# A change to a kernel

A Trainium2 kernel in raw Bass. Each change is traced through the code before it is run; then its result is given, and at the end why.

## The inputs

From the reference program:

~~~python
D_MODEL = 1024
BATCH = 1
SEQ = 512
DEPTH = 4
N_MIXERS = 3
N_HEADS = 16
HEAD_DIM = 64
Q_DIM = N_HEADS * HEAD_DIM
N_KV_HEADS = 4
GQA_GROUP = N_HEADS // N_KV_HEADS
WINDOW = 128
BLOCK = 128
GMLP_WIDTH = D_MODEL
GMLP_CHUNK = 128
GMLP_GROUPS = 8
GMLP_GROUP_DIM = GMLP_WIDTH // GMLP_GROUPS
KV_RANK = 128
IDX_HEADS = 8
IDX_DIM = 64
TOPK_MAX = 256
REL_BUCKETS = 32
REL_MAX_DIST = 128
D_FF = 2816
CONV_WIDTH = 3
EPS = 1e-6
SWA_IN = (N_HEADS + 2 * N_KV_HEADS) * HEAD_DIM
DSA_SPLITS = (Q_DIM, Q_DIM + KV_RANK, Q_DIM + KV_RANK + IDX_HEADS * IDX_DIM, Q_DIM + KV_RANK + IDX_HEADS * IDX_DIM + IDX_DIM)
DSA_IN = DSA_SPLITS[3] + IDX_HEADS
kernel_name = 'hybrid_swa_gmlp_dsa_convffn'
~~~

The reference program's inputs, by name, type and shape:

~~~text
x: float32 [1, 512, 1024]
rel_bias: float32 [32, 16]
l0_norm_pre_mix: float32 [1024]
l0_norm_post_mix: float32 [1024]
l0_attn_w_in: float32 [1024, 1536]
l0_attn_sinks: float32 [16]
l0_attn_w_out: float32 [1024, 1024]
l0_norm_pre_ffn: float32 [1024]
l0_norm_post_ffn: float32 [1024]
l0_ffn_w_up: float32 [1024, 5632]
l0_ffn_conv_w: float32 [3, 5632]
l0_ffn_conv_b: float32 [5632]
l0_ffn_w_down: float32 [2816, 1024]
l1_norm_pre_mix: float32 [1024]
l1_norm_post_mix: float32 [1024]
l1_gmlp_w_in: float32 [1024, 2048]
l1_gmlp_ln_g: float32 [1024]
l1_gmlp_ln_b: float32 [1024]
l1_gmlp_w_s: float32 [8, 128, 128]
l1_gmlp_b_s: float32 [8, 128]
l1_gmlp_w_out: float32 [1024, 1024]
l1_norm_pre_ffn: float32 [1024]
l1_norm_post_ffn: float32 [1024]
l1_ffn_w_up: float32 [1024, 5632]
l1_ffn_conv_w: float32 [3, 5632]
l1_ffn_conv_b: float32 [5632]
l1_ffn_w_down: float32 [2816, 1024]
l2_norm_pre_mix: float32 [1024]
l2_norm_post_mix: float32 [1024]
l2_dsa_w_in: float32 [1024, 1736]
l2_dsa_kv_norm: float32 [128]
l2_dsa_kidx_norm: float32 [64]
l2_dsa_w_uk: float32 [128, 16, 64]
l2_dsa_w_uv: float32 [128, 16, 64]
l2_dsa_w_out: float32 [1024, 1024]
l2_norm_pre_ffn: float32 [1024]
l2_norm_post_ffn: float32 [1024]
l2_ffn_w_up: float32 [1024, 5632]
l2_ffn_conv_w: float32 [3, 5632]
l2_ffn_conv_b: float32 [5632]
l2_ffn_w_down: float32 [2816, 1024]
l3_norm_pre_mix: float32 [1024]
l3_norm_post_mix: float32 [1024]
l3_attn_w_in: float32 [1024, 1536]
l3_attn_sinks: float32 [16]
l3_attn_w_out: float32 [1024, 1024]
l3_norm_pre_ffn: float32 [1024]
l3_norm_post_ffn: float32 [1024]
l3_ffn_w_up: float32 [1024, 5632]
l3_ffn_conv_w: float32 [3, 5632]
l3_ffn_conv_b: float32 [5632]
l3_ffn_w_down: float32 [2816, 1024]
~~~

## The kernel

This version passes the check below. Parts that the changes do not touch are left out, as marked.

~~~python
import math
from contextlib import ExitStack
import numpy as np
import concourse.bass as bass
from concourse import mybir
P = 128
D = 1024
SEQ = 512
DEPTH = 4
KT = D // P
TT = SEQ // P
HEADS = 16
HD = 64
KV_HEADS = 4
PAIRS = HEADS // 2
FF = 2816
FFT = FF // P
GROUPS = 8
IDX_HEADS = 8
TOPK = 128
BUCKETS = 32
MAX_DIST = 128
EPS = 1e-6
RING = 4
RAW = 2
AHEAD = RING
KINDS = [i % 3 for i in range(DEPTH)]
IN_SLABS = {0: 12, 1: 16, 2: 16}
OUT_SLABS = D // P
UP_SLABS = 2 * FFT
LAYER_SLABS = [IN_SLABS[k] + OUT_SLABS + UP_SLABS + FFT for k in KINDS]
BASE = [sum(LAYER_SLABS[:i]) for i in range(DEPTH)]
SLABS = sum(LAYER_SLABS)
UNITS = PAIRS * TT
ATT = {0: 0, 2: 1, 3: 2}
MASKED = -1.0e30
FUTURE = -1.0e38
TAKEN = -3.0e38
REV = 384
def bucket_rows():
    dist = np.maximum(255 - np.arange(REV), 0)
    exact = BUCKETS // 2
    df = np.maximum(dist, 1).astype(np.float32)
    large = exact + (np.log(df / np.float32(exact)) / np.float32(math.log(MAX_DIST / exact))
                     * np.float32(BUCKETS - exact)).astype(np.int32)
    bucket = np.where(dist < exact, dist, np.minimum(large, BUCKETS - 1))
    return (np.arange(BUCKETS)[:, None] == bucket[None, :]).astype(np.float32)
def build(nc, slabs, x_in, gains, conv, sinks, rel_bias, onehot, wsT, ln_g, ln_b, b_s, kv_g, kidx_g, out):
    f32, f32r, bf16 = mybir.dt.float32, mybir.dt.float32r, mybir.dt.bfloat16
    ALU = mybir.AluOpType
    ACT = mybir.ActivationFunctionType
    AX = mybir.AxisListType
    bias_dram = nc.dram_tensor("bias_dram", [P, HEADS, 2 * P], f32, kind="Internal").ap()
    bias_rows = nc.dram_tensor("bias_rows", [HEADS, REV], f32, kind="Internal").ap()
    with ExitStack() as ctx:
        def sb(name, shape, dt=f32):
            return ctx.enter_context(nc.sbuf_tensor(name, shape, dt))
        def sem(name):
            return ctx.enter_context(nc.semaphore(name))
# ... lines 60 to 62 left out
        x = sb("x", [P, TT, D])
        h_hi = sb("h_hi", [P, KT, SEQ], f32r)
        h_lo = sb("h_lo", [P, KT, SEQ], f32r)
        act = sb("act", [P, 24, SEQ])
        a_hi = sb("a_hi", [P, 2, SEQ], f32r)
        a_lo = sb("a_lo", [P, 2, SEQ], f32r)
        vbuf = sb("vbuf", [P, TT, D])
        work = sb("work", [P, 4, D])
        bias = sb("bias", [P, HEADS, 2 * P])
        g_post = sb("g_post", [P, D])
# ... lines 73 to 75 left out
        halves = sb("halves", [P, 2, P])
        mask = sb("mask", [P, TT - 1, SEQ], bf16)
        ident = sb("ident", [P, P])
        ident16 = sb("ident16", [P, P], bf16)
        sink_sb = sb("sink_sb", [P, 2, HEADS])
        nsink = sb("nsink", [P, 2, HEADS])
        kv_gain = sb("kv_gain", [P, P])
        kidx_gain = sb("kidx_gain", [P, HD])
        rb_sb = sb("rb_sb", [BUCKETS, HEADS])
        ss = sb("ss", [P, 16])
# ... lines 86 to 100 left out
        ps = ctx.enter_context(nc.psum_tensor("ps", [P, 8, SEQ], f32))
# ... lines 102 to 130 left out
        xn_made = sem("xn_made")
        xn_T = sem("xn_T")
        h_hi_made = sem("h_hi_made")
        h_made = sem("h_made")
        tap2 = sem("tap2")
        tap1 = sem("tap1")
        tap0 = sem("tap0")
        silu_done = sem("silu_done")
        gated = sem("gated")
        a_hi_made = sem("a_hi_made")
        a_made = sem("a_made")
        kv_ready = sem("kv_ready")
        q_ev = sem("q_ev")
        q_staged = sem("q_staged")
        s_done = sem("s_done")
        s_added = sem("s_added")
        s_max = sem("s_max")
        negm_made = sem("negm_made")
        sm_ready = sem("sm_ready")
        p_made = sem("p_made")
        pT_done = sem("pT_done")
        pT_ev0 = sem("pT_ev0")
        pT_ev1 = sem("pT_ev1")
        dsum_made = sem("dsum_made")
        rden_made = sem("rden_made")
        o_done = sem("o_done")
        o_ev = sem("o_ev")
        oT_done = sem("oT_done")
        oT_ev = sem("oT_ev")
        v_ev = sem("v_ev")
        bn1 = sem("bn1")
        bn2 = sem("bn2")
        bn_ms = sem("bn_ms")
        bn_rt = sem("bn_rt")
        bn_r = sem("bn_r")
        ln1 = sem("ln1")
        ln2 = sem("ln2")
        ln_done = sem("ln_done")
        ws_masked = sem("ws_masked")
        u_ev = sem("u_ev")
        mix_done = sem("mix_done")
        mix_b = sem("mix_b")
        mix_u = sem("mix_u")
        ix_ss = sem("ix_ss")
# ... lines 175 to 192 left out
        K_AT, Q_AT, QI_AT, SC_AT, KI_AT = 8, 16, 0, 4, 7
        WS = act[:, 8:10, :].rearrange("p a (g t) -> p (a g) t", t=P)
        LNG = act[:, 10:12, :]
        LNB = act[:, 12:14, :]
        BS = act[:, 14:16, :].rearrange("p a (g t) -> p (a g) t", t=P)
        U_AT = 16
        EXTRA = 5
        def two(ap):
            return ap.rearrange("p (a b) -> p a b", a=2)
        def toks(t):
            return slice(t * P, (t + 1) * P)
        def lagged(i, j, lag):
            j -= lag
            if j < 0:
                if isinstance(i, int) and i == 0:
                    return None
                return i - 1, j + 2 * TT
            return i, j
        def unit_no(a, i, j):
            return 2 * TT * i + (UNITS * a + j)
        def keys(kind, b):
            return list(range(b + 1)) if kind == 2 else [t for t in (b - 1, b) if t >= 0]
        BODIES = PAIRS // 2
        block = ctx.enter_context(nc.Block())
        @block.sync
        def _(sp):
            for r in range(RAW):
                sp.dma_start(raw[:, r, :], slabs[r]).then_inc(raw_in[r], 16)
            with sp.Fori(1, SLABS // RAW) as i:
                for r in range(RAW):
                    sp.wait_ge(lo_made, RAW * i + (r - RAW + 1))
                    sp.dma_start(raw[:, r, :], slabs[RAW * i + r]).then_inc(raw_in[r], 16)
            sp.wait_ge(out_done, 16 * TT)
        @block.gpsimd
        def _(pool):
            pool.memset(ident[:, :], 0.0).then_inc(consts_made, 1)
            pool.memset(ident16[:, :], 0.0).then_inc(consts_made, 1)
            pool.wait_ge(consts_made, 2)
            for m in (ident, ident16):
                pool.affine_select(out=m[:, :], in_=m[:, :], compare_op=ALU.not_equal, fill=1.0, base=0,
                                   pattern=[[-1, P]], channel_multiplier=1).then_inc(consts_made, 1)
            def mask_bias(a, kind):
                pool.wait_ge(bias_in, 16 * (a + 1))
                cur = bias[:, :, P:2 * P]
                pool.affine_select(out=cur, in_=cur, compare_op=ALU.is_ge, fill=MASKED, base=0,
                                   pattern=[[0, HEADS], [-1, P]], channel_multiplier=1).then_inc(bias_ready, 1)
                prev = bias[:, :, 0:P]
                if kind == 0:
                    pool.wait_ge(bias_ready, BIAS_READY[a] - 1)
                    pool.affine_select(out=prev, in_=prev, compare_op=ALU.is_gt, fill=MASKED, base=0,
                                       pattern=[[0, HEADS], [1, P]], channel_multiplier=-1).then_inc(bias_ready, 1)
            def stage_queries(a):
                pool.wait_ge(halves_made, 1)
                pool.wait_ge(q_ev, PAIRS * (a + 1))
                def body(i, first):
                    for j in range(2 * TT):
                        b = j % TT
                        if not (first and j < TT):
                            pool.wait_ge(s_done, unit_no(a, i, j) - TT + 1)
                        pool.wait_ge(halves_made, 1)
                        pool.tensor_tensor(q_stage[:, b, :, :],
                                           act[:, 2 * i + (Q_AT + j // TT), toks(b)].unsqueeze(1).to_broadcast([P, 2, P]),
                                           halves[:, :, :], ALU.mult).then_inc(q_staged, 1)
# ... lines 256 to 274 left out
        def _(sc):
            def split_hi(c, i=0):
                if isinstance(i, int) and c + 4 * i >= SLABS:
                    return
                sc.wait_ge(raw_in[c % RAW], 32 * i + 16 * (c // RAW + 1))
                if not (isinstance(i, int) and c + 4 * i < RING):
                    sc.wait_ge(w_used, 4 * i + (c - RING + 1))
                sc.activation(w_hi[:, c % RING, :], raw[:, c % RAW, :], ACT.Copy).then_inc(hi_made, 1)
            def load_gains(k):
                if k > 0:
                    sc.wait_ge(xn_made, TT * k)
                    sc.dma_start(g_post[:, :], gains[2 * k - 1].partition_broadcast(P)).then_inc(gains_in, 16)
                if k < 2 * DEPTH:
                    sc.dma_start(g_pre[:, :], gains[2 * k].partition_broadcast(P)).then_inc(gains_in, 16)
            def make_bias(part):
                if part == 0:
                    sc.wait_ge(rows_sb, 1)
                    sc.dma_start(bias_rows, act[0:HEADS, 1, 0:REV]).then_inc(rows_out, 16)
                elif part == 1:
                    sc.wait_ge(rows_out, 16)
                    rows = bass.AP(bias_rows.tensor, P - 1, [[REV, HEADS], [-1, P], [1, 2 * P]])
                    sc.dma_start(bias_dram.rearrange("q h s -> h q s"), rows).then_inc(rows_out, 16)
                else:
                    sc.wait_ge(rows_out, 32)
                    load_bias()
            def load_bias():
                sc.dma_start(bias[:, :, :], bias_dram).then_inc(bias_in, 16)
            def norms(k, n):
                post, pre = k > 0, k < 2 * DEPTH
                def sq_post(t):
                    if t < TT - 1:
                        sc.wait_ge(m_done, (TT - 1) * (k - 1) + t + 1)
                    else:
                        sc.wait_ge(w_used, n)
                    if t == 2 and pre:
                        sc.wait_ge(pre_ss, TT * k + 2)
                    elif t > 0:
                        sc.wait_ge(post_ss, TT * (k - 1) + t)
                    sc.activation(two(work[:, 1, :]), ps[:, 2 * t:2 * t + 2, :], ACT.Square,
                                  accum_out=ss[:, t:t + 1]).then_inc(post_ss, 1)
                def root_post(t):
                    sc.wait_ge(post_ms, TT * (k - 1) + t + 1)
                    sc.activation(rt[:, t:t + 1], ms[:, t:t + 1], ACT.Sqrt).then_inc(post_rt, 1)
                def sq_pre(t):
                    if post:
                        sc.wait_ge(x_new, TT * (k - 1) + t + 1)
                    else:
                        sc.wait_ge(x_loaded[t], 16)
                    if post and t in (0, 2):
                        sc.wait_ge(post_ss, TT * (k - 1) + t + 2)
                    elif t > 0:
                        sc.wait_ge(pre_ss, TT * k + t)
                    sc.activation(work[:, 1, :], x[:, t, :], ACT.Square,
                                  accum_out=ss[:, 4 + t:5 + t]).then_inc(pre_ss, 1)
                def root_pre(t):
                    sc.wait_ge(pre_ms, TT * k + t + 1)
                    sc.activation(rt[:, 4 + t:5 + t], ms[:, 4 + t:5 + t], ACT.Sqrt).then_inc(pre_rt, 1)
                def hi(t):
                    sc.wait_ge(xn_T, TT * k + t + 1)
                    sc.activation(h_hi[:, :, toks(t)], ps[:, 2 * t:2 * t + 2, :].rearrange(
                        "p a (k t) -> p (a k) t", t=P), ACT.Copy).then_inc(h_hi_made, 1)
                def store(t):
                    sc.wait_ge(x_new, TT * (k - 1) + t + 1)
                    sc.dma_start(out[0, toks(t), :], x[:, t, :]).then_inc(out_done, 16)
                for t in (0, 2):
# ... lines 340 to 361 left out
                    if pre:
                        sq_pre(t + 1)
                        root_pre(t + 1)
                    if not pre:
                        store(t)
                        store(t + 1)
                if pre:
                    if not post:
                        hi(2)
                    hi(3)
            def down(n0, tiles, ready, r0, first=False):
                def a_part(c, i=0):
                    sc.wait_ge(ready, 4 * i + (r0 + c + 1))
                    if not (isinstance(i, int) and 4 * i + c < 2):
                        sc.wait_ge(w_used, 4 * i + (n0 + c - 1))
                    sc.wait_ge(consts_in, 16 * EXTRA)
                    sc.activation(a_hi[:, c % 2, :], act[:, 4 * i + c, :], ACT.Copy).then_inc(a_hi_made, 1)
                if first:
                    a_part(0)
                    a_part(1)
                    return
                loops = (tiles - 2) // 4 if n0 + tiles < SLABS else (tiles - AHEAD) // 4
                if loops < 2:
                    loops = 0
                if loops:
                    with sc.Fori(0, loops) as i:
                        for j in range(4):
                            a_part(j + 2, i)
                            split_hi(n0 + j + AHEAD, i)
                for c in range(4 * loops, tiles - 2):
                    a_part(c + 2)
                    split_hi(n0 + c + AHEAD)
            def attention(L):
                a, kind = ATT[L], KINDS[L]
                def evac_pT(i, j):
                    u, b, par = unit_no(a, i, j), j % TT, j % 2
                    w = len(keys(kind, b)) * P
                    sc.wait_ge(pT_done, u + 1)
                    if not (isinstance(i, int) and i == 0 and j < 2):
                        sc.wait_ge(o_done, u - 1)
                    sc.activation(work[:, 2 + par, 0:w], ps[:, 4, 0:w], ACT.Copy).then_inc(pT_ev0, 1)
                def exps(i, j):
                    u, b, par = unit_no(a, i, j), j % TT, j % 2
                    w = len(keys(kind, b)) * P
                    sc.wait_ge(sm_ready, u + 1)
                    for e in range(2):
                        s = work[:, par, e * SEQ:e * SEQ + w]
                        last = sc.activation(s, s, ACT.Exp, bias=negm[:, par, e:e + 1],
                                             accum_out=den[:, par, e:e + 1])
                    if kind == 0:
                        last = sc.activation(es[:, par, :], es_in[:, par, :], ACT.Exp)
                    last.then_inc(p_made, 1)
                def evac_oT(i, j):
                    u = unit_no(a, i, j)
                    sc.wait_ge(oT_done, u + 1)
                    sc.wait_ge(consts_in, 16 * EXTRA)
                    sc.activation(act[:, 2 * i + j // TT, :], ps[:, 7, :], ACT.Copy).then_inc(oT_ev, 1)
                def step(i, j, fresh=True):
                    if (v := lagged(i, j, 2)) and (fresh or j < 2):
                        evac_pT(*v)
                    if fresh:
                        exps(i, j)
                    if (v := lagged(i, j, 4)) and v[1] % TT == TT - 1:
                        evac_oT(*v)
                for j in range(2 * TT):
# ... lines 427 to 431 left out
                for j in range(4):
                    step(BODIES, j, fresh=False)
            def swa_in(L):
                n, a = BASE[L], ATT[L]
                for c in range(4):
                    split_hi(n + c + AHEAD)
                for m in range(PAIRS):
                    sc.wait_ge(w_used, n + 4 + m + 1)
                    sc.activation(act[:, Q_AT + m, :], ps[:, 4 + m % 4, :], ACT.Copy, scale=HD ** -0.5).then_inc(q_ev, 1)
                    split_hi(n + 4 + m + AHEAD)
                    if L == 0 and m < 3:
                        make_bias(m)
# ... lines 444 to 460 left out
            def dsa_in(L):
# ... lines 462 to 464 left out
                for t in range(TT):
                    sc.activation(work[:, 1, toks(t)], pin[:, t, 0:P], ACT.Square, accum_out=ss[:, 8 + t:9 + t])
                for t in range(TT):
                    last = sc.activation(work[:, 1, SEQ + HD * t:SEQ + HD * t + HD], pin[:, t, P:P + HD], ACT.Square,
                                         accum_out=ss[:, 12 + t:13 + t])
                last.then_inc(ix_ss, 1)
# ... lines 471 to 474 left out
                for m in range(IDX_HEADS // 2):
                    sc.wait_ge(w_used, n + 2 + m + 1)
                    sc.activation(act[:, QI_AT + m, :], ps[:, 2 + m, :], ACT.Copy).then_inc(qi_ev, 1)
                    split_hi(n + 2 + m + AHEAD)
                sc.wait_ge(ix_T, 1)
                sc.activation(a_hi[:, 0, :], ps[:, 6, :], ACT.Copy).then_inc(c_hi_made, 1)
                for r in range((TT - 1) * IDX_HEADS):
                    w = (r // IDX_HEADS + 2) * P
                    sc.wait_ge(isc_mm, r + 1)
                    if r >= 2:
                        sc.wait_ge(isc_sum, r - 1)
                    sc.activation(work[:, 1, SEQ * (r % 2):SEQ * (r % 2) + w], ps[:, 4 + r % 4, 0:w],
                                  ACT.Relu).then_inc(isc_relu, 1)
                for o in range(16):
                    if o % 8 == 7:
                        sc.wait_ge(w_used, n + 6 + o // 8 + 1)
                    else:
                        sc.wait_ge(kvp_mm, o // 8 * 7 + o % 8 + 1)
                    dst = act[:, K_AT + o, :] if o < 8 else vbuf[:, (o - 8) // 2, (o % 2) * SEQ:(o % 2 + 1) * SEQ]
                    sc.activation(dst, ps[:, o % 4, :], ACT.Copy).then_inc(kvp_ev, 1)
                    if o % 8 == 7:
                        split_hi(n + 6 + o // 8 + AHEAD)
                for m in range(PAIRS):
                    sc.wait_ge(w_used, n + 8 + m + 1)
                    sc.activation(act[:, Q_AT + m, :], ps[:, 4 + m % 4, :], ACT.Copy, scale=HD ** -0.5).then_inc(q_ev, 1)
                    split_hi(n + 8 + m + AHEAD)
            def ffn_up(L, n0):
                def pair(c, i=0):
                    par = c % 2
                    n = 4 * i + (n0 + 2 * c)
                    for e in range(2):
                        sc.wait_ge(w_used, n + e + 1)
                        if not e and not (isinstance(i, int) and i == 0):
                            sc.wait_ge(gated, 2 * i + (FFT * L + c - 1))
                        sc.wait_ge(consts_in, 16 * EXTRA)
# ... lines 510 to 513 left out
                    sc.wait_ge(tap0, 4 * i + (UP_SLABS * L + 2 * c + 1))
                    sc.activation(work[:, par, 0:SEQ], work[:, par, 0:SEQ], ACT.Silu).then_inc(silu_done, 1)
                    split_hi(n0 + 2 * c + 1 + AHEAD, i)
                for c in range(2):
# ... lines 518 to 565 left out
        def _(ve):
            def split_lo(c, i=0):
                if isinstance(i, int) and c + 4 * i >= SLABS:
                    return
                ve.wait_ge(hi_made, 4 * i + (c + 1))
                ve.tensor_tensor(w_lo[:, c % RING, :], raw[:, c % RAW, :], w_hi[:, c % RING, :].bitcast(f32),
                                 ALU.subtract).then_inc(lo_made, 1)
            def norms(k, n):
# ... lines 574 to 579 left out
                def ms_post(t):
                    ve.wait_ge(post_ss, p0 + t + 1)
                    ve.tensor_scalar(ms[:, t:t + 1], ss[:, t:t + 1], 1.0 / D, EPS, ALU.mult, ALU.add).then_inc(post_ms, 1)
                def add(t):
                    ve.wait_ge(post_rt, p0 + t + 1)
                    ve.reciprocal(rinv[:, t:t + 1], rt[:, t:t + 1]).then_inc(post_r, 1)
                    ve.wait_ge(post_r, p0 + t + 1)
                    ve.scalar_tensor_tensor(two(work[:, 0, :]), ps[:, 2 * t:2 * t + 2, :], rinv[:, t:t + 1],
                                            two(g_post[:, :]), ALU.mult, ALU.mult).then_inc(post_y, 1)
                    ve.wait_ge(post_y, p0 + t + 1)
                    ve.tensor_tensor(x[:, t, :], x[:, t, :], work[:, 0, :], ALU.add).then_inc(x_new, 1)
                def ms_pre(t):
                    ve.wait_ge(pre_ss, q0 + t + 1)
                    ve.tensor_scalar(ms[:, 4 + t:5 + t], ss[:, 4 + t:5 + t], 1.0 / D, EPS,
                                     ALU.mult, ALU.add).then_inc(pre_ms, 1)
                def norm(t):
                    ve.wait_ge(pre_rt, q0 + t + 1)
                    ve.reciprocal(rinv[:, 4 + t:5 + t], rt[:, 4 + t:5 + t]).then_inc(pre_r, 1)
                    ve.wait_ge(pre_r, q0 + t + 1)
                    ve.scalar_tensor_tensor(work[:, 2 + t % 2, :], x[:, t, :], rinv[:, 4 + t:5 + t], g_pre[:, :],
                                            ALU.mult, ALU.mult).then_inc(xn_made, 1)
                def lo(t):
                    ve.wait_ge(h_hi_made, q0 + t + 1)
                    ve.tensor_tensor(h_lo[:, :, toks(t)], ps[:, 2 * t:2 * t + 2, :].rearrange(
                        "p a (k t) -> p (a k) t", t=P), h_hi[:, :, toks(t)].bitcast(f32), ALU.subtract).then_inc(h_made, 1)
# ... lines 605 to 619 left out
                if post:
                    add(2)
                    ms_post(3)
                if not pre:
                    add(3)
                    return
                split_lo(n + 2)
                ms_pre(2)
# ... lines 628 to 633 left out
                norm(3)
                if not post:
                    lo(2)
                lo(3)
            def down(n0, tiles, a0, first=False):
                def a_part(c, i=0):
                    ve.wait_ge(a_hi_made, 4 * i + (a0 + c + 1))
                    ve.tensor_tensor(a_lo[:, c % 2, :], act[:, 4 * i + c, :], a_hi[:, c % 2, :].bitcast(f32),
                                     ALU.subtract).then_inc(a_made, 1)
                if first:
                    a_part(0)
                    a_part(1)
                    return
                loops = (tiles - 2) // 4 if n0 + tiles < SLABS else (tiles - AHEAD) // 4
                if loops < 2:
                    loops = 0
                if loops:
                    with ve.Fori(0, loops) as i:
                        for j in range(4):
                            a_part(j + 2, i)
                            split_lo(n0 + j + AHEAD, i)
                for c in range(4 * loops, tiles - 2):
                    a_part(c + 2)
                    split_lo(n0 + c + AHEAD)
            def attention(L):
                a, kind = ATT[L], KINDS[L]
                def add_bias(i, j):
                    u, b, par = unit_no(a, i, j), j % TT, j % 2
                    w = len(keys(kind, b)) * P
                    near = min(w, 2 * P)
                    tail = w - near
                    h = 4 * i + 2 * (j // TT)
                    s = work[:, par, :].rearrange("p (e c) -> p e c", e=2)
                    ve.wait_ge(s_done, u + 1)
                    if not (isinstance(i, int) and i == 0 and j < 2):
                        ve.wait_ge(pT_done, u - 1)
                    ve.wait_ge(bias_ready, BIAS_READY[a])
                    last = ve.tensor_tensor(s[:, :, tail:w], ps[:, 2 * par:2 * par + 2, tail:w],
                                            bias[:, bass.ds(h, 2), 2 * P - near:2 * P], ALU.add)
                    if tail:
                        last = ve.tensor_tensor(s[:, :, 0:tail], ps[:, 2 * par:2 * par + 2, 0:tail],
                                                bias[:, bass.ds(h, 2), 0:1].to_broadcast([P, 2, tail]), ALU.add)
                    last.then_inc(s_added, 1)
                def maxima(i, j):
                    u, b, par = unit_no(a, i, j), j % TT, j % 2
                    w = len(keys(kind, b)) * P
                    s = work[:, par, :].rearrange("p (e c) -> p e c", e=2)
                    ve.wait_ge(s_added, u + 1)
                    ve.tensor_reduce(mx[:, par, :], s[:, :, 0:w], AX.X, ALU.max).then_inc(s_max, 1)
                def negated(i, j):
                    u, par, h, w0 = unit_no(a, i, j), j % 2, 4 * i + 2 * (j // TT), a // 2
                    ve.wait_ge(s_max, u + 1)
                    if kind == 0:
                        ve.wait_ge(nsink_made, 1)
                        ve.scalar_tensor_tensor(negm[:, par, :], mx[:, par, :], -1.0, nsink[:, w0, bass.ds(h, 2)],
                                                ALU.mult, ALU.min).then_inc(negm_made, 1)
                    else:
                        ve.tensor_scalar(negm[:, par, :], mx[:, par, :], -1.0, None, ALU.mult).then_inc(sm_ready, 1)
                def sink_in(i, j):
                    par, h, w0 = j % 2, 4 * i + 2 * (j // TT), a // 2
                    ve.wait_ge(negm_made, unit_no(w0, i, j) + 1)
                    ve.tensor_tensor(es_in[:, par, :], negm[:, par, :], sink_sb[:, w0, bass.ds(h, 2)],
                                     ALU.add).then_inc(sm_ready, 1)
                def evac_pT(i, j):
                    u, b, par = unit_no(a, i, j), j % TT, j % 2
                    w = len(keys(kind, b)) * P
                    ve.wait_ge(pT_done, u + 1)
                    if not (isinstance(i, int) and i == 0 and j < 2):
                        ve.wait_ge(o_done, u - 1)
                    ve.tensor_copy(work[:, 2 + par, SEQ:SEQ + w], ps[:, 5, 0:w]).then_inc(pT_ev1, 1)
                def total(i, j):
                    u, par = unit_no(a, i, j), j % 2
                    ve.wait_ge(p_made, u + 1)
                    ve.tensor_tensor(dsum[:, par, :], den[:, par, :], es[:, par, :], ALU.add).then_inc(dsum_made, 1)
                def reciprocals(i, j):
                    u, par = unit_no(a, i, j), j % 2
                    if kind == 0:
                        ve.wait_ge(dsum_made, unit_no(a // 2, i, j) + 1)
                    else:
                        ve.wait_ge(p_made, u + 1)
                    if not (isinstance(i, int) and i == 0 and j < 2):
                        ve.wait_ge(o_ev, u - 1)
                    of = dsum if kind == 0 else den
                    ve.reciprocal(rden[:, par, :], of[:, par, :]).then_inc(rden_made, 1)
                def evac_o(i, j):
                    u, par = unit_no(a, i, j), j % 2
                    ve.wait_ge(o_done, u + 1)
                    ve.wait_ge(rden_made, u + 1)
                    if not (isinstance(i, int) and i == 0 and j < 2):
                        ve.wait_ge(oT_done, u - 1)
                    ve.tensor_tensor(o_sb[:, par, :].rearrange("p (e d) -> p e d", e=2),
                                     ps[:, 6, 0:P].rearrange("p (e d) -> p e d", e=2),
                                     rden[:, par, :].unsqueeze(2).to_broadcast([P, 2, HD]), ALU.mult).then_inc(o_ev, 1)
                def step(i, j, fresh=True):
                    one = lagged(i, j, 1) if fresh or j < 1 else None
                    two_ = lagged(i, j, 2) if fresh or j < 2 else None
                    three = lagged(i, j, 3) if fresh or j < 3 else None
                    if fresh:
                        add_bias(i, j)
                    if three:
                        evac_o(*three)
                    if fresh:
                        maxima(i, j)
                    if one and kind == 0:
                        total(*one)
                    if fresh:
                        negated(i, j)
                    if one:
                        reciprocals(*one)
                    if fresh and kind == 0:
                        sink_in(i, j)
                    if two_:
                        evac_pT(*two_)
                for j in range(2 * TT):
                    step(0, j)
                with ve.Fori(1, BODIES) as i:
                    for j in range(2 * TT):
                        step(i, j)
                down(BASE[L] + IN_SLABS[kind], OUT_SLABS, 30 * L, first=True)
                for j in range(3):
                    step(BODIES, j, fresh=False)
            def swa_in(L):
                n, a = BASE[L], ATT[L]
                for g in range(2):
                    ve.wait_ge(w_used, n + g + 1)
                    for e in range(2):
                        for half in range(2):
                            last = ve.tensor_copy(act[HD * half:HD * half + HD, K_AT + 2 * g + e, :],
                                                  ps[HD * e:HD * e + HD, g, :])
                    split_lo(n + g + AHEAD)
                ve.wait_ge(w_used, n + 4)
                ve.tensor_copy(vbuf[:, :, 0:256], ps[:, 2:4, :].rearrange("p a (t c) -> p (a t) c", c=256))\
                  .then_inc(kv_ready, 1)
                if L == 0:
                    ve.wait_ge(rows_mm, 1)
                    ve.tensor_copy(act[0:HEADS, 1, 0:REV], ps[0:HEADS, 7, 0:REV]).then_inc(rows_sb, 1)
                    ve.wait_ge(consts_in, 16 * EXTRA)
                    ve.tensor_scalar(nsink[:, :, :], sink_sb[:, :, :], -1.0, None, ALU.mult).then_inc(nsink_made, 1)
                split_lo(n + 2 + AHEAD)
                split_lo(n + 3 + AHEAD)
                for m in range(PAIRS):
                    split_lo(n + 4 + m + AHEAD)
            def gmlp_in(L):
# ... lines 777 to 781 left out
                for t in range(TT):
                    for q in range(2):
                        last = ve.bn_stats(bnst[:, t, q, :], vbuf[:, t, q * SEQ:(q + 1) * SEQ])
                last.then_inc(bn1, 1)
                ve.wait_ge(bn1, 1)
# ... lines 787 to 800 left out
                for t in range(TT):
                    ve.wait_ge(ln1, t + 1)
                    ve.tensor_tensor(two(vbuf[:, t, :]), two(vbuf[:, t, :]), LNG, ALU.mult).then_inc(ln2, 1)
                for t in range(TT):
                    ve.wait_ge(ln2, t + 1)
                    ve.tensor_tensor(two(vbuf[:, t, :]), two(vbuf[:, t, :]), LNB, ALU.add).then_inc(ln_done, 1)
                for g in range(4, GROUPS):
                    split_lo(n + 8 + g + AHEAD)
                for g in range(GROUPS):
                    tmp = work[:, 0, SEQ * (g % 2):SEQ * (g % 2) + SEQ]
                    ve.wait_ge(mix_done, g + 1)
                    ve.tensor_tensor(tmp.rearrange("p (n t) -> p n t", t=P),
# ... lines 813 to 819 left out
            def dsa_in(L):
                n, a = BASE[L], ATT[L]
                pin = ps[:, 0:2, :].rearrange("p a (t c) -> p (a t) c", c=256)
                cn = work[:, 0, 0:SEQ].rearrange("p (t c) -> p t c", c=P)
                kn = work[:, 0, SEQ:D].rearrange("p (t c) -> p t c", c=P)
                ve.wait_ge(ix_ss, 1)
                ve.tensor_scalar(ms[:, 8:12], ss[:, 8:12], 1.0 / P, EPS, ALU.mult, ALU.add)
                ve.tensor_scalar(ms[:, 12:16], ss[:, 12:16], 1.0 / HD, EPS, ALU.mult, ALU.add).then_inc(ix_ms, 1)
                ve.tensor_scalar(wi[:, :, :], pin[:, :, P + HD:P + HD + IDX_HEADS],
                                 IDX_HEADS ** -0.5 * HD ** -0.5, None, ALU.mult)
                ve.wait_ge(ix_rt, 1)
                ve.reciprocal(rinv[:, 8:16], rt[:, 8:16]).then_inc(ix_r, 1)
# ... lines 832 to 835 left out
                for t in range(TT):
                    for e in range(2):
                        last = ve.scalar_tensor_tensor(kn[:, t, HD * e:HD * e + HD], pin[:, t, P:P + HD],
                                                       rinv[:, 12 + t:13 + t], kidx_gain[:, :], ALU.mult, ALU.mult)
                last.then_inc(ix_n, 1)
# ... lines 841 to 846 left out
                for r in range((TT - 1) * IDX_HEADS):
                    b, h = r // IDX_HEADS + 1, r % IDX_HEADS
                    w = (b + 1) * P
                    score, relu = act[:, SC_AT + b - 1, 0:w], work[:, 1, SEQ * (r % 2):SEQ * (r % 2) + w]
                    ve.wait_ge(isc_relu, r + 1)
                    if h == 0:
                        ve.tensor_scalar(score, relu, wi[:, b, 0:1], None, ALU.mult).then_inc(isc_sum, 1)
                    else:
                        ve.wait_ge(isc_sum, r)
# ... lines 856 to 901 left out
            ve.memset(halves[0:HD, 0, :], 1.0)
            ve.memset(halves[HD:P, 1, :], 1.0).then_inc(halves_made, 1)
            split_lo(0)
            split_lo(1)
# ... lines 906 to 920 left out
        def _(pe):
            def forward(c, i, bank):
                s = c % RING
                pe.wait_ge(lo_made, 4 * i + (c + 1))
                for k in range(KT):
                    hi, lo = w_hi[:, s, k * P:(k + 1) * P], w_lo[:, s, k * P:(k + 1) * P]
                    pe.matmul(ps[:, bank, :], hi, h_hi[:, k, :], start=k == 0, stop=False)
                    pe.matmul(ps[:, bank, :], hi, h_lo[:, k, :], start=False, stop=False)
                    last = pe.matmul(ps[:, bank, :], lo, h_hi[:, k, :], start=False, stop=k == KT - 1)
                last.then_inc(w_used, 1)
            def forward_half(n, bank, half):
                s, two_tiles = n % RING, slice(half * 2 * P, (half + 1) * 2 * P)
                for k in range(KT):
                    hi, lo = w_hi[:, s, k * P:(k + 1) * P], w_lo[:, s, k * P:(k + 1) * P]
                    o = ps[:, bank, two_tiles]
                    pe.matmul(o, hi, h_hi[:, k, two_tiles], start=k == 0, stop=False)
                    pe.matmul(o, hi, h_lo[:, k, two_tiles], start=False, stop=False)
                    last = pe.matmul(o, lo, h_hi[:, k, two_tiles], start=False, stop=k == KT - 1)
                if half:
                    last.then_inc(w_used, 1)
            def forward_pair_tile(n, bank, t):
                s = n % RING
                o = ps[:, bank + t // 2, 256 * (t % 2):256 * (t % 2) + 256]
                for k in range(KT):
                    hi, lo = h_hi[:, k, toks(t)], h_lo[:, k, toks(t)]
                    whi, wlo = w_hi[:, s:s + 2, k * P:(k + 1) * P], w_lo[:, s:s + 2, k * P:(k + 1) * P]
                    pe.matmul(o, hi, whi, start=k == 0, stop=False)
                    pe.matmul(o, hi, wlo, start=False, stop=False)
                    last = pe.matmul(o, lo, whi, start=False, stop=k == KT - 1)
                if t == TT - 1:
                    last.then_inc(w_used, 2)
            def forward_pair(n, bank):
                pe.wait_ge(lo_made, n + 2)
                for t in range(TT):
                    forward_pair_tile(n, bank, t)
            def down(n0, tiles, a0, free):
                def block_of(c, i, t, first=False, final=False):
                    s = (n0 + c) % RING
                    hi, lo = a_hi[:, c % 2, toks(t)], a_lo[:, c % 2, toks(t)]
                    for a, w, begin, end in ((hi, w_hi, first, False), (hi, w_lo, False, False), (lo, w_hi, False, final)):
                        for half in range(2):
                            last = pe.matmul(ps[:, 2 * t + half, :], a, w[:, s, half * SEQ:(half + 1) * SEQ],
                                             start=begin, stop=end)
                    return last
                def arrived(c, i=0):
                    pe.wait_ge(a_made, 4 * i + (a0 + c + 1))
                    pe.wait_ge(lo_made, 4 * i + (n0 + c + 1))
                def tile(c, i=0):
                    arrived(c, i)
                    first = isinstance(i, int) and c + 4 * i == 0
                    for t in ((2, 3, 0, 1) if first else range(TT)):
                        if first and t in free:
                            pe.wait_ge(*free[t])
                        last = block_of(c, i, t, first=first)
                    last.then_inc(w_used, 1)
# ... lines 976 to 992 left out
            def norms_and(k, n, kinds):
                def transposes(t):
                    pe.wait_ge(xn_made, TT * k + t + 1)
                    for q in range(KT):
                        last = pe.transpose(ps[:, 2 * t + q // 4, (q % 4) * P:(q % 4 + 1) * P],
                                            work[:, 2 + t % 2, q * P:(q + 1) * P], ident[:, :])
                    last.then_inc(xn_T, 1)
                def part(g, half):
                    if kinds[g]:
                        forward_pair_tile(n + 2 * g, 2 * g, 2 * half)
                    else:
                        forward_half(n + 2 * g, 2 * g, half)
                    if g == 1 and half == 0:
                        transposes(2)
                    if kinds[g]:
                        forward_pair_tile(n + 2 * g, 2 * g, 2 * half + 1)
                    else:
                        forward_half(n + 2 * g + 1, 2 * g + 1, half)
                transposes(0)
                transposes(1)
                pe.wait_ge(lo_made, n + 2)
                pe.wait_ge(h_made, TT * k + 2)
                part(0, 0)
                pe.wait_ge(lo_made, n + 4)
                part(1, 0)
                transposes(3)
                pe.wait_ge(h_made, TT * k + 4)
                part(0, 1)
                part(1, 1)
            def attention(L):
                a, kind = ATT[L], KINDS[L]
                kv_there = (mask_made, TT - 1) if kind == 2 else (kv_ready, a // 2 + 1)
                def scores(i, j):
                    u, b, par = unit_no(a, i, j), j % TT, j % 2
                    t0, w = keys(kind, b)[0], len(keys(kind, b)) * P
                    kv = i if kind == 0 else 2 * i + j // TT
                    pe.wait_ge(q_staged, u + 1)
                    if not (isinstance(i, int) and i == 0 and j < 2):
                        pe.wait_ge(s_added, u - 1)
                    pe.wait_ge(*kv_there)
                    for e in range(2):
                        o = ps[:, 2 * par + e, 0:w]
                        masked = kind == 2 and b > 0
                        if masked:
                            pe.matmul(o, ident16[:, :], mask[:, b - 1, 0:w], start=True, stop=False)
                        last = pe.matmul(o, q_stage[:, b, e, :], act[:, kv + K_AT, t0 * P:t0 * P + w],
                                         start=not masked, stop=True)
                    last.then_inc(s_done, 1)
                def transposes(i, j):
                    u, b, par = unit_no(a, i, j), j % TT, j % 2
                    pe.wait_ge(p_made, u + 1)
                    if not (isinstance(i, int) and i == 0 and j < 1):
                        pe.wait_ge(pT_ev0, u)
                        pe.wait_ge(pT_ev1, u)
                    for e in range(2):
                        for t in range(len(keys(kind, b))):
                            last = pe.transpose(ps[:, 4 + e, toks(t)],
                                                work[:, par, e * SEQ + t * P:e * SEQ + (t + 1) * P], ident[:, :])
                    last.then_inc(pT_done, 1)
                def values(i, j):
                    u, b, par = unit_no(a, i, j), j % TT, j % 2
                    tiles = keys(kind, b)
                    pe.wait_ge(pT_ev0, u + 1)
                    pe.wait_ge(pT_ev1, u + 1)
                    if not (isinstance(i, int) and i == 0 and j < 1):
                        pe.wait_ge(o_ev, u)
                    pe.wait_ge(*kv_there)
                    for e in range(2):
                        col = HD * i if kind == 0 else 4 * HD * i + HD * (2 * (j // TT) + e)
                        for q, t in enumerate(tiles):
                            last = pe.matmul(ps[:, 6, HD * e:HD * e + HD],
                                             work[:, 2 + par, e * SEQ + q * P:e * SEQ + (q + 1) * P],
                                             vbuf[:, t, bass.ds(col, HD)], start=q == 0, stop=q == len(tiles) - 1)
                    last.then_inc(o_done, 1)
                def out_T(i, j):
                    u, b, par = unit_no(a, i, j), j % TT, j % 2
                    pe.wait_ge(o_ev, u + 1)
                    if b == 0 and not (isinstance(i, int) and i == 0 and j < TT):
                        pe.wait_ge(oT_ev, 2 * i + (PAIRS * a + j // TT))
                    pe.transpose(ps[:, 7, toks(b)], o_sb[:, par, :], ident[:, :]).then_inc(oT_done, 1)
                def step(i, j, fresh=True):
                    if fresh:
                        scores(i, j)
                    if (v := lagged(i, j, 2)) and (fresh or j < 2):
                        transposes(*v)
                    if (v := lagged(i, j, 3)) and (fresh or j < 3):
                        values(*v)
                    if (v := lagged(i, j, 4)) and (fresh or j < 4):
                        out_T(*v)
                for j in range(2 * TT):
                    step(0, j)
                with pe.Fori(1, BODIES) as i:
                    for j in range(2 * TT):
                        step(i, j)
                for j in range(4):
                    step(BODIES, j, fresh=False)
            def swa_in(L):
                n, a = BASE[L], ATT[L]
                if L == 0:
                    pe.wait_ge(rows_in, 32)
                    pe.matmul(ps[0:HEADS, 7, 0:REV], rb_sb[:, :], act[0:BUCKETS, 0, 0:REV], start=True, stop=True)\
                      .then_inc(rows_mm, 1)
                for m in range(PAIRS):
                    if L == 0 and m == 3:
                        pe.wait_ge(rows_sb, 1)
                    if m >= 4:
                        pe.wait_ge(q_ev, PAIRS * a + m - 3)
                    forward(n + 4 + m, 0, 4 + m % 4)
            def gmlp_in(L):
                n = BASE[L]
                def mix(g):
                    pe.wait_ge(ln_done, TT)
                    pe.wait_ge(ws_masked, 1)
                    if g >= 4:
                        pe.wait_ge(mix_b, g - 3)
                    for c in range(TT):
                        last = pe.matmul(ps[:, 4 + g % 4, toks(c)], vbuf[:, c, g * P:(g + 1) * P], WS[:, g, :],
                                         start=True, stop=True)
                    last.then_inc(mix_done, 1)
# ... lines 1112 to 1124 left out
            def dsa_in(L):
# ... lines 1126 to 1129 left out
                for part in range(2):
                    for t in range(TT):
                        last = pe.transpose(ps[:, 6 + part, toks(t)],
                                            work[:, 0, part * SEQ + t * P:part * SEQ + (t + 1) * P], ident[:, :])
                last.then_inc(ix_T, 1)
                pe.wait_ge(qi_ev, IDX_HEADS // 2)
                pe.wait_ge(c_made, 1)
                for r in range((TT - 1) * IDX_HEADS):
                    b, h = r // IDX_HEADS + 1, r % IDX_HEADS
                    e = HD * (h % 2)
                    if r >= 4:
                        pe.wait_ge(isc_relu, r - 3)
                    pe.matmul(ps[:, 4 + r % 4, 0:(b + 1) * P], act[e:e + HD, QI_AT + h // 2, toks(b)],
                              act[e:e + HD, KI_AT, 0:(b + 1) * P], start=True, stop=True).then_inc(isc_mm, 1)
                for o in range(16):
                    slab, m = n + 6 + o // 8, o % 8
# ... lines 1146 to 1154 left out
                    else:
                        cols = slice((m % 2) * SEQ, (m % 2 + 1) * SEQ)
                        parts = [(a_hi[:, 0, toks(m // 2)], w_hi[:, s, cols]), (a_hi[:, 0, toks(m // 2)], w_lo[:, s, cols]),
                                 (a_lo[:, 0, toks(m // 2)], w_hi[:, s, cols])]
# ... lines 1159 to 1169 left out
            def ffn_up(L, n0):
                def pair(c, i=0):
                    par = c % 2
                    pe.wait_ge(tap0, 4 * i + (UP_SLABS * L + 2 * c - 2))
                    forward(n0 + 2 * c, i, 2 * par)
                    forward(n0 + 2 * c + 1, i, 2 * par + 1)
                with pe.Fori(1, FFT // 2) as i:
                    for c in range(2):
                        pair(c, i)
# ... lines 1179 to 1197 left out
BIAS_READY = [2, 3, 5]
def lay_out(inputs):
    def forward(w):
        n = w.shape[1] // P
        return list(w.reshape(KT, P, n, P).transpose(2, 1, 0, 3).reshape(n, P, D))
    def down(w):
        return list(w.reshape(-1, P, D))
    get = {k: np.asarray(v) for k, v in inputs.items()}
    slabs = []
    for L, kind in enumerate(KINDS):
# ... lines 1208 to 1239 left out
def kernel(**inputs):
    import concourse.bacc as bacc
    from concourse.bass_utils import run_bass_kernel_spmd
    nc = bacc.Bacc("TRN2", target_bir_lowering=False, num_devices=1, dynamic_dma_scratch_size=8192)
    arrays = lay_out(inputs)
    args = [nc.dram_tensor(n, a.shape, mybir.dt.from_np(a.dtype), kind="ExternalInput").ap() for n, a in arrays.items()]
    out = nc.dram_tensor("out", (1, SEQ, D), mybir.dt.float32, kind="ExternalOutput").ap()
    build(nc, *args, out)
    r = run_bass_kernel_spmd(nc, [arrays], core_ids=[0])
    return r.results[0]["out"]
~~~

## The check

Each version is built for the chip and then run in the instruction-level simulator with its race detector on. The run must end, and the outputs must be finite and agree with the reference within bounds. A version can fail by a data race, a semaphore race, a deadlock, NaN or inf, wrong values, a read of memory that it has not written, or a refusal by the build. The simulator fills memory that was never written with NaN and refuses most reads of bytes that still belong to an earlier tile.

## Change 1, to the kernel above

~~~diff
--- before.py
+++ after.py
@@ -149,8 +149,7 @@
         sm_ready = sem("sm_ready")
         p_made = sem("p_made")
         pT_done = sem("pT_done")
-        pT_ev0 = sem("pT_ev0")
-        pT_ev1 = sem("pT_ev1")
+        pT_ev = sem("pT_ev")
         dsum_made = sem("dsum_made")
         rden_made = sem("rden_made")
         o_done = sem("o_done")
@@ -212,6 +211,12 @@
             return 2 * TT * i + (UNITS * a + j)
         def keys(kind, b):
             return list(range(b + 1)) if kind == 2 else [t for t in (b - 1, b) if t >= 0]
+        def score_banks(kind, par):
+            if kind == 0:
+                return two(ps[:, 2 * par, :])
+            return ps[:, 2 * par:2 * par + 2, :]
+        def out_bank(kind, par):
+            return 2 * par + 1 if kind == 0 else 6
         BODIES = PAIRS // 2
         block = ctx.enter_context(nc.Block())
         @block.sync
@@ -399,7 +404,7 @@
                     sc.wait_ge(pT_done, u + 1)
                     if not (isinstance(i, int) and i == 0 and j < 2):
                         sc.wait_ge(o_done, u - 1)
-                    sc.activation(work[:, 2 + par, 0:w], ps[:, 4, 0:w], ACT.Copy).then_inc(pT_ev0, 1)
+                    sc.activation(two(work[:, 2 + par, :])[:, :, 0:w], ps[:, 4:6, 0:w], ACT.Copy).then_inc(pT_ev, 1)
                 def exps(i, j):
                     u, b, par = unit_no(a, i, j), j % TT, j % 2
                     w = len(keys(kind, b)) * P
@@ -668,10 +673,10 @@
                     if not (isinstance(i, int) and i == 0 and j < 2):
                         ve.wait_ge(pT_done, u - 1)
                     ve.wait_ge(bias_ready, BIAS_READY[a])
-                    last = ve.tensor_tensor(s[:, :, tail:w], ps[:, 2 * par:2 * par + 2, tail:w],
+                    last = ve.tensor_tensor(s[:, :, tail:w], score_banks(kind, par)[:, :, tail:w],
                                             bias[:, bass.ds(h, 2), 2 * P - near:2 * P], ALU.add)
                     if tail:
-                        last = ve.tensor_tensor(s[:, :, 0:tail], ps[:, 2 * par:2 * par + 2, 0:tail],
+                        last = ve.tensor_tensor(s[:, :, 0:tail], score_banks(kind, par)[:, :, 0:tail],
                                                 bias[:, bass.ds(h, 2), 0:1].to_broadcast([P, 2, tail]), ALU.add)
                     last.then_inc(s_added, 1)
                 def maxima(i, j):
@@ -694,13 +699,6 @@
                     ve.wait_ge(negm_made, unit_no(w0, i, j) + 1)
                     ve.tensor_tensor(es_in[:, par, :], negm[:, par, :], sink_sb[:, w0, bass.ds(h, 2)],
                                      ALU.add).then_inc(sm_ready, 1)
-                def evac_pT(i, j):
-                    u, b, par = unit_no(a, i, j), j % TT, j % 2
-                    w = len(keys(kind, b)) * P
-                    ve.wait_ge(pT_done, u + 1)
-                    if not (isinstance(i, int) and i == 0 and j < 2):
-                        ve.wait_ge(o_done, u - 1)
-                    ve.tensor_copy(work[:, 2 + par, SEQ:SEQ + w], ps[:, 5, 0:w]).then_inc(pT_ev1, 1)
                 def total(i, j):
                     u, par = unit_no(a, i, j), j % 2
                     ve.wait_ge(p_made, u + 1)
@@ -722,28 +720,25 @@
                     if not (isinstance(i, int) and i == 0 and j < 2):
                         ve.wait_ge(oT_done, u - 1)
                     ve.tensor_tensor(o_sb[:, par, :].rearrange("p (e d) -> p e d", e=2),
-                                     ps[:, 6, 0:P].rearrange("p (e d) -> p e d", e=2),
+                                     ps[:, out_bank(kind, par), 0:P].rearrange("p (e d) -> p e d", e=2),
                                      rden[:, par, :].unsqueeze(2).to_broadcast([P, 2, HD]), ALU.mult).then_inc(o_ev, 1)
                 def step(i, j, fresh=True):
                     one = lagged(i, j, 1) if fresh or j < 1 else None
-                    two_ = lagged(i, j, 2) if fresh or j < 2 else None
                     three = lagged(i, j, 3) if fresh or j < 3 else None
                     if fresh:
                         add_bias(i, j)
-                    if three:
-                        evac_o(*three)
                     if fresh:
                         maxima(i, j)
                     if one and kind == 0:
                         total(*one)
                     if fresh:
                         negated(i, j)
+                    if fresh and kind == 0:
+                        sink_in(i, j)
+                    if three:
+                        evac_o(*three)
                     if one:
                         reciprocals(*one)
-                    if fresh and kind == 0:
-                        sink_in(i, j)
-                    if two_:
-                        evac_pT(*two_)
                 for j in range(2 * TT):
                     step(0, j)
                 with ve.Fori(1, BODIES) as i:
@@ -1031,7 +1026,7 @@
                         pe.wait_ge(s_added, u - 1)
                     pe.wait_ge(*kv_there)
                     for e in range(2):
-                        o = ps[:, 2 * par + e, 0:w]
+                        o = score_banks(kind, par)[:, e, 0:w]
                         masked = kind == 2 and b > 0
                         if masked:
                             pe.matmul(o, ident16[:, :], mask[:, b - 1, 0:w], start=True, stop=False)
@@ -1042,8 +1037,7 @@
                     u, b, par = unit_no(a, i, j), j % TT, j % 2
                     pe.wait_ge(p_made, u + 1)
                     if not (isinstance(i, int) and i == 0 and j < 1):
-                        pe.wait_ge(pT_ev0, u)
-                        pe.wait_ge(pT_ev1, u)
+                        pe.wait_ge(pT_ev, u)
                     for e in range(2):
                         for t in range(len(keys(kind, b))):
                             last = pe.transpose(ps[:, 4 + e, toks(t)],
@@ -1052,15 +1046,15 @@
                 def values(i, j):
                     u, b, par = unit_no(a, i, j), j % TT, j % 2
                     tiles = keys(kind, b)
-                    pe.wait_ge(pT_ev0, u + 1)
-                    pe.wait_ge(pT_ev1, u + 1)
-                    if not (isinstance(i, int) and i == 0 and j < 1):
-                        pe.wait_ge(o_ev, u)
+                    pe.wait_ge(pT_ev, u + 1)
+                    turns = 2 if kind == 0 else 1
+                    if not (isinstance(i, int) and i == 0 and j < turns):
+                        pe.wait_ge(o_ev, u - turns + 1)
                     pe.wait_ge(*kv_there)
                     for e in range(2):
                         col = HD * i if kind == 0 else 4 * HD * i + HD * (2 * (j // TT) + e)
                         for q, t in enumerate(tiles):
-                            last = pe.matmul(ps[:, 6, HD * e:HD * e + HD],
+                            last = pe.matmul(ps[:, out_bank(kind, par), HD * e:HD * e + HD],
                                              work[:, 2 + par, e * SEQ + q * P:e * SEQ + (q + 1) * P],
                                              vbuf[:, t, bass.ds(col, HD)], start=q == 0, stop=q == len(tiles) - 1)
                     last.then_inc(o_done, 1)
~~~

### Trace

**Step 1. The hunks in order.**
- Semaphores `pT_ev0` and `pT_ev1` become a single `pT_ev`.
- New helpers. `score_banks(kind, par)` gives kind 0 one bank, `2*par`, split into two halves of 256 columns. Kind 2 keeps banks `2*par` and `2*par+1`. `out_bank` is `2*par+1` for kind 0 and 6 for kind 2.
- ScalarE `evac_pT` now reads `ps[:, 4:6, 0:w]`, writes both halves of `work[:, 2+par]`, and increments `pT_ev`.
- VectorE `add_bias` reads through `score_banks`.
- VectorE `evac_pT` is deleted with its waits on `pT_done` and `o_done`.
- VectorE `evac_o` reads `out_bank`. In `step`, `sink_in` now precedes `evac_o`, and `evac_o` still precedes `reciprocals`.
- TensorE `scores` writes through `score_banks`.
- TensorE `transposes` waits on `pT_ev`.
- TensorE `values` waits on `pT_ev`, and on `o_ev` with `turns` 2 or 1, and writes `out_bank`.

**Step 2. Shapes and operand legality.** `ps[:, 2*par, :]` is [128, 512], so `two` gives [128, 2, 256]. For kind 0, `keys` has one or two tiles, so w is 128 or 256, `near = w` and `tail = 0`. The add takes PSUM [128, 2, w], bias [128, 2, w] and SBUF out [128, 2, w]: one PSUM input, which the Trainium skill permits. `scores` takes `[:, e, 0:w]`, at most 256 fp32 inside one bank. In the copy, `two(work[:, 2+par, :])` is [128, 2, 512], cut to w ≤ 512, against `ps[:, 4:6, 0:w]`, also [128, 2, w]. Head e lands at `e*SEQ`, the place `values` reads. A ScalarE read across two banks already occurs in `sq_post`, and the skill states that one instruction may read several PSUM banks on this chip. The shapes agree.

**Step 3. Do the two heads' scores damage each other in one bank?** For kind 0 `masked` is false, so each head is one matmul with `start=True, stop=True`. Head 1's start clears written-bits over bank `2*par`, but not data, and no later matmul accumulates onto head 0. Head 0's columns 0:w and head 1's 256:256+w are disjoint. In `values`, head 0's group (q = 0, then q = 1) ends before head 1's start. Scores for other units go to even banks and outputs to odd banks, so no start from `scores` falls inside an output group. Closed by `start=q == 0` and the loop order.

**Step 4. Is an odd bank rewritten while being read?** `values(u)` for kind 0 waits `o_ev >= u - 1`, meaning `evac_o(u-2)` is complete. That unit is the previous user of bank `2*par+1`. For u = 2 (bank 1) the wait is 1, unit 0's evacuation. For u = 13 (bank 3) it is 12, which covers unit 11. For u = 31 it is 30, which covers unit 29. Meanwhile VectorE may read the other odd bank or an even bank, never this one. Kind 2 keeps bank 6 with `turns = 1`, waiting `o_ev >= u`, as that single bank needs.

**Step 5. The exempt units j = 0 and 1 at a layer's start.** Banks 1 and 3 last held K and V projections. VectorE reads bank 1 in the g = 1 copy, and banks 2:4 in the copy that does `.then_inc(kv_ready, 1)`. VectorE is a strict FIFO; the later copy also follows an intervening wait on `w_used`. `scores` and `values` both do `pe.wait_ge(*kv_there)`, with value 1 in layer 0 and 2 in layer 3. The newly exempt j = 1 is therefore still behind the bank 3 read. Query projections use banks 4 to 7 only.

**Step 6. Score banks.** `scores(u)` waits `s_added >= u-1`, so `add_bias(u-2)` has read bank `2*par`. The add for kind 0 is one instruction covering both heads and carries the increment. For u = 0 and 1, the `kv_ready` wait covers the earlier reads.

**Step 7. The merged evacuation.** `transposes(u)` writes banks 4 and 5 after `pT_ev >= u`, so the single copy of unit u-1 has read both. `evac_pT(u)` waits `pT_done >= u+1`, and `o_done >= u-1`, so `values(u-2)` has finished with `work[:, 2+par]`. `values(u)` waits `pT_ev >= u+1`. In unit 0 the destination may have been written by VectorE `norm`. Those rows were read by TensorE transposes before attention's transposes, and MATMULs complete in program order, so `pT_done` covers them. For kind 2, `p_made` follows `sm_ready` from VectorE, so its earlier writes are also behind the copy. `pT_ev` has one incrementing engine, and no clear of it is printed.

**Step 8. What did VectorE lose with its removed waits?** It no longer waits on `pT_done` in an evacuation, but `add_bias(u)` still waits `pT_done >= u-1` before rewriting `work[:, par]`. After attention it reuses `work` in `norms`; `evac_o` of the last unit waits `o_done` for all `values`, which come after the last transposes and `pT_ev`. That orders both the TensorE reads and the ScalarE writes before it.

**Step 9. Small buffers under the new order.** New kind 0 step u is: add_bias(u), maxima(u), total(u-1), negated(u), sink_in(u), evac_o(u-3), reciprocals(u-1).
- `negm` and `es_in` of parity u are read by `exps(u-2)`. `total(u-1)` waits `p_made >= u` ahead of both rewrites. For kind 2, `add_bias` waiting on `pT_done` covers `exps(u-2)`.
- `sink_in(u)` waits for its own `negm_made`.
- `den` and `es` are rewritten by `exps(u)` after `sm_ready >= u+1`. The VectorE readers of unit u-2 ran in step u-1, ahead of that increment in a strict FIFO.
- `rden` of parity u-1 is read by `evac_o(u-3)`, and `reciprocals(u-1)` waits `o_ev >= u-2`. At u = 3, `evac_o(0)` is issued first and raises it to 1, so there is no self-wait.
- `o_sb` keeps its `oT_done` wait.

**Step 10. Can the moved `evac_o` close a cycle?** At step 10, TensorE needs `add_bias(8)`, `exps(8)`, `evac_pT(7)` from ScalarE step 9, and for `out_T(6)` `evac_o(6)` from VectorE step 9. VectorE step 10 needs TensorE step 10 and `exps(9)`. ScalarE step 10 needs TensorE step 10 and VectorE step 10 through `sm_ready`. Every edge goes to an earlier step, or runs TensorE → VectorE → ScalarE within the step. `evac_o(7)` needs `values(7)`, which needs `pT_ev >= 8` from ScalarE step 9, not step 10's `exps`. First trips: step 3 runs `values(0)`, then `evac_o(0)`. No cycle.

**Step 11. The drain.** ScalarE copies units 30 and 31 at j = 0 and 1 (`fresh or j < 2`). VectorE j = 0 does total(31), evac_o(29), reciprocals(31) needing `o_ev` 30 in layer 0: supplied by unit 29. Then evac_o(30) and evac_o(31) follow. The call `down(..., first=True)` sits before this drain as before; VectorE no longer owes TensorE a pT copy there. ScalarE's matching lines are partly left out.

**Step 12. The next user of banks 1 and 3.** The output projection writes all eight banks, with `free` in left-out lines. TensorE itself waited `o_ev >= u+1` in `out_T` for the last unit, so work placed after that drain follows all odd-bank reads. The calling lines and any remaining use of the old semaphore names are left out; nothing printed still uses those names.

**Step 13. Weighing.** No fault follows from the printed lines. The riskiest new access is `values` writing banks 1 and 3 with a two-unit turn. It is closed by `pe.wait_ge(o_ev, u - turns + 1)`, and at the layer start by `kv_there`. The remaining doubt lies in the omitted `down` call. The forecast is that the version passes.

Verdict before the run: it passes the check (chance of passing: 90 in 100).

### Result

The version passed the check.

## Why change 1 passed

A near version failed with a data race:

~~~text
PsumBankConflict: PSUM bank conflict (core 0): DVE READ(ps) and the earlier PE WRITE(ps) both use PSUM bank 6, partitions 0-31, and nothing orders them: the earlier instruction is PE instruction #443 and engine DVE is only synchronized with PE instructions through #433.
Prior Instruction I-7083 :  PE Matmult out=[dt.float32@ps_set+3264:[[4096, 128], [1, 64]]] in=[dt.float32@vbuf_set+1024:[[4096, 128], [1, 64]], dt.float32@work_set+3712:[[4096, 128], [1, 128]]] start_tensor_calc=False stop_tensor_calc=True tile_size=(128, 128) tile_position=(0, 0)  update:S[o_done]++1
[cut]
~~~

From that version to this one:

~~~diff
--- before.py
+++ after.py
@@ -212,4 +212,10 @@
         def keys(kind, b):
             return list(range(b + 1)) if kind == 2 else [t for t in (b - 1, b) if t >= 0]
+        def score_banks(kind, par):
+            if kind == 0:
+                return two(ps[:, 2 * par, :])
+            return ps[:, 2 * par:2 * par + 2, :]
+        def out_bank(kind, par):
+            return 2 * par + 1 if kind == 0 else 6
         BODIES = PAIRS // 2
         block = ctx.enter_context(nc.Block())
@@ -668,8 +674,8 @@
                         ve.wait_ge(pT_done, u - 1)
                     ve.wait_ge(bias_ready, BIAS_READY[a])
-                    last = ve.tensor_tensor(s[:, :, tail:w], ps[:, 2 * par:2 * par + 2, tail:w],
+                    last = ve.tensor_tensor(s[:, :, tail:w], score_banks(kind, par)[:, :, tail:w],
                                             bias[:, bass.ds(h, 2), 2 * P - near:2 * P], ALU.add)
                     if tail:
-                        last = ve.tensor_tensor(s[:, :, 0:tail], ps[:, 2 * par:2 * par + 2, 0:tail],
+                        last = ve.tensor_tensor(s[:, :, 0:tail], score_banks(kind, par)[:, :, 0:tail],
                                                 bias[:, bass.ds(h, 2), 0:1].to_broadcast([P, 2, tail]), ALU.add)
                     last.then_inc(s_added, 1)
@@ -715,5 +721,5 @@
                         ve.wait_ge(oT_done, u - 1)
                     ve.tensor_tensor(o_sb[:, par, :].rearrange("p (e d) -> p e d", e=2),
-                                     ps[:, 6, P * par:P * par + P].rearrange("p (e d) -> p e d", e=2),
+                                     ps[:, out_bank(kind, par), 0:P].rearrange("p (e d) -> p e d", e=2),
                                      rden[:, par, :].unsqueeze(2).to_broadcast([P, 2, HD]), ALU.mult).then_inc(o_ev, 1)
                 def step(i, j, fresh=True):
@@ -1021,5 +1027,5 @@
                     pe.wait_ge(*kv_there)
                     for e in range(2):
-                        o = ps[:, 2 * par + e, 0:w]
+                        o = score_banks(kind, par)[:, e, 0:w]
                         masked = kind == 2 and b > 0
                         if masked:
@@ -1042,11 +1048,12 @@
                     tiles = keys(kind, b)
                     pe.wait_ge(pT_ev, u + 1)
-                    if not (isinstance(i, int) and i == 0 and j < 2):
-                        pe.wait_ge(o_ev, u - 1)
+                    turns = 2 if kind == 0 else 1
+                    if not (isinstance(i, int) and i == 0 and j < turns):
+                        pe.wait_ge(o_ev, u - turns + 1)
                     pe.wait_ge(*kv_there)
                     for e in range(2):
                         col = HD * i if kind == 0 else 4 * HD * i + HD * (2 * (j // TT) + e)
                         for q, t in enumerate(tiles):
-                            last = pe.matmul(ps[:, 6, P * par + HD * e:P * par + HD * e + HD],
+                            last = pe.matmul(ps[:, out_bank(kind, par), HD * e:HD * e + HD],
                                              work[:, 2 + par, e * SEQ + q * P:e * SEQ + (q + 1) * P],
                                              vbuf[:, t, bass.ds(col, HD)], start=q == 0, stop=q == len(tiles) - 1)
~~~

The easiest break was the output bank. `values(u)` may start after `evac_o(u-2)` while VectorE still reads unit u-1's result, so two units in flight must not share a bank.

The near version kept both in bank 6, at columns `P * par`, and waited only `o_ev >= u - 1`. The message names a PE write at `ps_set+3264`: 3264 = 6·512 + 192, so bank 6, parity 1, head 1. Operands `work_set+3712` (3072 + 512 + 128) and `vbuf_set+1024` fit q = 1 of a b = 1 unit. The DVE read is likely `evac_o` of the preceding even unit, whose only wait on `values` is for its own `o_done`.

Disjoint columns did not help: the message reports the conflict by bank and partitions. The Trainium skill's PSUM page gives the same rule for the chip, by bank and 32-partition quadrant.

The passing version has two cures. Kind 0 packs both heads' scores into bank `2*par`, so `out_bank` can give units banks 1 and 3 in turn; `pe.wait_ge(o_ev, u - turns + 1)` with `turns` 2 then covers unit u-2, the bank's last user. Kind 2 stays in bank 6 with `turns` 1, waiting `o_ev >= u`. At layer start, `pe.wait_ge(*kv_there)` holds PE until VectorE has read banks 1 and 3.

The trace in hindsight. Step 4 decided it: it paired each odd bank's rewrite with the evacuation of unit u-2 and kept bank 6 at one turn. Recounted, u = 2 waits 1, u = 13 waits 12 (covers unit 11), u = 31 waits 30 (covers unit 29). Step 5 closed the start of the layer. Steps 11 and 12 leaned on left-out lines: part of ScalarE's attention loop, the `free` argument of `down`, and any remaining use of the old semaphore names. The pass settles these open doubts for the simulator; nothing was run on a chip.

To carry over. When a change lets TensorE run one unit further ahead of the engine that evacuates its PSUM result, check that units in flight use different banks or different 32-partition quadrants, not just different columns, and that the wait count matches the number of banks for each layer kind.
